# A change to a kernel

A Trainium2 kernel in Tile for eight cores. Each change is traced through the code before it is run; then its result is given, and at the end why.

## The reference

~~~python
import math
import jax, jax.numpy as jnp
from jax import lax
import numpy as np
D_MODEL = 1024
BATCH = 1
SEQ = 2048
DEPTH = 1
CHUNK = 64
Q_BLOCK = 128
HEAD_DIM = 64
D_MIX = D_MODEL
A_HEADS = 8
A_WIDTH = A_HEADS * HEAD_DIM
A_KV_DIM = HEAD_DIM
IDX_HEADS = 4
IDX_DIM = 64
TOPK_MAX = 256
B_HEADS = 8
B_KV_HEADS = 2
B_GROUP = B_HEADS // B_KV_HEADS
B_WIDTH = B_HEADS * HEAD_DIM
WINDOW = 128
WIN_CHUNKS = WINDOW // CHUNK
N_ALIBI = A_HEADS + B_HEADS
ALPHA = (2 * DEPTH) ** 0.25
BETA = (8 * DEPTH) ** -0.25
LN_EPS = 1e-5
SPLITS = (A_WIDTH, A_KV_DIM, A_KV_DIM, A_WIDTH, IDX_HEADS * IDX_DIM, IDX_DIM, IDX_HEADS,
          B_WIDTH, B_KV_HEADS * HEAD_DIM, B_KV_HEADS * HEAD_DIM, B_WIDTH)
IN_COLS = sum(SPLITS)
V_SLICES = (2, 9)
kernel_name = "hybrid_dsa_swa_sink_deepnorm"
def alibi_slopes(n):
    return np.array([2.0 ** (-8.0 * (i + 1) / n) for i in range(n)], dtype=np.float32)
def layer_norm(x, g, b):
    xf = x.astype(jnp.float32)
    mu = jnp.mean(xf, axis=-1, keepdims=True)
    var = jnp.mean(jnp.square(xf - mu), axis=-1, keepdims=True)
    y = (xf - mu) * lax.rsqrt(var + LN_EPS)
    return (y * g.astype(jnp.float32) + b.astype(jnp.float32)).astype(x.dtype)
def sparse_indexed_attention(qa, ka, va, qi, ki, wi, slopes):
    bn, L, _ = qa.shape
    k_top = min(TOPK_MAX, L // 4)
    n_blk = L // Q_BLOCK
    q_b = qa.reshape(bn, n_blk, Q_BLOCK, A_HEADS, HEAD_DIM).transpose(1, 0, 2, 3, 4)
    qi_b = qi.reshape(bn, n_blk, Q_BLOCK, IDX_HEADS, IDX_DIM).transpose(1, 0, 2, 3, 4)
    w_b = wi.reshape(bn, n_blk, Q_BLOCK, IDX_HEADS).transpose(1, 0, 2, 3)
    key_chunk = jnp.arange(L) // CHUNK
    idx_scale = IDX_HEADS ** -0.5 * IDX_DIM ** -0.5
    attn_scale = HEAD_DIM ** -0.5
    slopes = jnp.asarray(slopes)
    def one_block(args):
        blk, q_blk, qi_blk, w_blk = args
        t = blk * Q_BLOCK + jnp.arange(Q_BLOCK)
        t_chunk = t // CHUNK
        dots = jnp.einsum('bqhd,bsd->bqhs', qi_blk, ki).astype(jnp.float32)
        score = jnp.einsum('bqh,bqhs->bqs', w_blk.astype(jnp.float32) * idx_scale,
                           jax.nn.relu(dots))
        visible = key_chunk[None, :] <= t_chunk[:, None]
        score = jnp.where(visible[None], score, -jnp.inf)
        _, idx = lax.top_k(score, k_top)
        k_sel = jax.vmap(lambda kk, ii: kk[ii])(ka, idx)
        v_sel = jax.vmap(lambda vv, ii: vv[ii])(va, idx)
        logits = jnp.einsum('bqhd,bqkd->bqhk', q_blk, k_sel).astype(jnp.float32) * attn_scale
        dist = jnp.abs(t[None, :, None] - idx).astype(jnp.float32)
        logits = logits - slopes[None, None, :, None] * dist[:, :, None, :]
        valid = (idx // CHUNK) <= t_chunk[None, :, None]
        logits = jnp.where(valid[:, :, None, :], logits, -jnp.inf)
        p = jax.nn.softmax(logits, axis=-1).astype(v_sel.dtype)
        return jnp.einsum('bqhk,bqkd->bqhd', p, v_sel)
    out = lax.map(one_block, (jnp.arange(n_blk), q_b, qi_b, w_b))
    return out.transpose(1, 0, 2, 3, 4).reshape(bn, L, A_WIDTH)
def sink_window_attention(qb, kb, vb, sinks, slopes):
    bn, L, _ = qb.shape
    nc = L // CHUNK
    q = qb.reshape(bn, nc, CHUNK, B_KV_HEADS, B_GROUP, HEAD_DIM)
    k = kb.reshape(bn, nc, CHUNK, B_KV_HEADS, HEAD_DIM)
    v = vb.reshape(bn, nc, CHUNK, B_KV_HEADS, HEAD_DIM)
    pad = ((0, 0), (WIN_CHUNKS - 1, 0), (0, 0), (0, 0), (0, 0))
    kp = jnp.pad(k, pad)
    vp = jnp.pad(v, pad)
    k_band = jnp.concatenate([kp[:, j:j + nc] for j in range(WIN_CHUNKS)], axis=2)
    v_band = jnp.concatenate([vp[:, j:j + nc] for j in range(WIN_CHUNKS)], axis=2)
    logits = jnp.einsum('bcqkgd,bcskd->bckgqs', q, k_band).astype(jnp.float32) * HEAD_DIM ** -0.5
    chunk_ids = jnp.arange(nc)[:, None]
    q_pos = chunk_ids * CHUNK + jnp.arange(CHUNK)[None, :]
    k_pos = (chunk_ids - (WIN_CHUNKS - 1)) * CHUNK + jnp.arange(WINDOW)[None, :]
    dist = jnp.abs(q_pos[:, :, None] - k_pos[:, None, :]).astype(jnp.float32)
    sl = jnp.asarray(slopes).reshape(B_KV_HEADS, B_GROUP)
    logits = logits - sl[None, None, :, :, None, None] * dist[None, :, None, None, :, :]
    valid = k_pos >= 0
    logits = jnp.where(valid[None, :, None, None, None, :], logits, -jnp.inf)
    sink = jnp.broadcast_to(sinks.astype(jnp.float32).reshape(1, 1, B_KV_HEADS, B_GROUP, 1, 1),
                            logits.shape[:-1] + (1,))
    p = jax.nn.softmax(jnp.concatenate([logits, sink], axis=-1), axis=-1)[..., :-1]
    out = jnp.einsum('bckgqs,bcskd->bcqkgd', p.astype(v_band.dtype), v_band)
    return out.reshape(bn, L, B_WIDTH)
def hybrid_mixer(x, w_in, w_out, sinks):
    proj = jnp.einsum('bld,dc->blc', x, w_in)
    offsets = [int(o) for o in np.cumsum(SPLITS)[:-1]]
    qa, ka, va, ga, qi, ki, wi, qb, kb, vb, gb = jnp.split(proj, offsets, axis=-1)
    slopes = alibi_slopes(N_ALIBI)
    ya = sparse_indexed_attention(qa, ka, va, qi, ki, wi, slopes[0::2])
    yb = sink_window_attention(qb, kb, vb, sinks, slopes[1::2])
    y = jnp.concatenate([ya * jax.nn.silu(ga), yb * jax.nn.silu(gb)], axis=-1)
    return jnp.einsum('blc,cd->bld', y, w_out)
def setup_float32(seed: int = 0) -> dict:
    key = jax.random.key(0)
    k_x, k_in, k_out, k_sink, k_g, k_b = jax.random.split(key, 6)
    x = jax.random.normal(k_x, (BATCH, SEQ, D_MODEL), jnp.float32)
    col_scale = np.concatenate([np.full((s,), BETA if i in V_SLICES else 1.0, np.float32)
                                for i, s in enumerate(SPLITS)])
    w_in = (jax.random.normal(k_in, (DEPTH, D_MODEL, IN_COLS), jnp.float32)
            * (D_MODEL ** -0.5) * jnp.asarray(col_scale))
    w_out = jax.random.normal(k_out, (DEPTH, D_MIX, D_MODEL), jnp.float32) * (D_MIX ** -0.5) * BETA
    sinks = jax.random.normal(k_sink, (DEPTH, B_HEADS), jnp.float32) * 0.5
    ln_g = 1.0 + 0.02 * jax.random.normal(k_g, (DEPTH, D_MODEL), jnp.float32)
    ln_b = 0.02 * jax.random.normal(k_b, (DEPTH, D_MODEL), jnp.float32)
    return {"x": x, "w_in": w_in, "w_out": w_out, "sinks": sinks, "ln_g": ln_g, "ln_b": ln_b}
def reference_float32(x, w_in, w_out, sinks, ln_g, ln_b):
    for layer in range(DEPTH):
        y = hybrid_mixer(x, w_in[layer], w_out[layer], sinks[layer])
        x = layer_norm(ALPHA * x + y, ln_g[layer], ln_b[layer])
    return x
_drawn_inputs = setup_float32
def setup_float32(seed=0):
    import zlib
    import numpy as np
    out = dict(_drawn_inputs(seed))
    spreads = {}
    factors = {}
    for name, (base, spread) in spreads.items():
        noise = np.random.default_rng([zlib.crc32(name.encode()), seed]).standard_normal(out[name].shape)
        drawn = base * np.exp(spread * noise) if base else spread * noise
        out[name] = __import__('jax').numpy.asarray(drawn.astype(out[name].dtype))
    for name, factor in factors.items():
        out[name] = (out[name] * factor).astype(out[name].dtype)
    return out
def setup_inputs():
    return {k: jnp.asarray(v).astype(jnp.bfloat16) for k, v in setup_float32(0).items()}
def reference(**inputs):
    out = reference_float32(**{k: v.astype(jnp.float32) for k, v in inputs.items()})
    return jax.tree.map(lambda v: v.astype(jnp.bfloat16), out)
~~~

## The kernel

This version passes the check below. Parts that the changes do not touch are left out, as marked.

~~~python
import math
from statistics import NormalDist
import numpy as np
import ml_dtypes
import concourse.bass as bass
import concourse.tile as tile
from concourse import mybir
from concourse.kernels.custom_comms.mesh import tile_mesh_einops_device
from concourse.libnrt import PhysicalAddress, get_dma_mask_from_physical
from concourse.replica_groups import logical_to_physical_core_id
BF = mybir.dt.bfloat16
F32 = mybir.dt.float32
ACTF = mybir.ActivationFunctionType
ALU = mybir.AluOpType
AX = mybir.AxisListType
# ... lines 16 to 28 stand in the diff
    h = v.astype(bf)
    m = (v - h.astype(np.float32)).astype(bf)
    l = (v - h.astype(np.float32) - m.astype(np.float32)).astype(bf)
    return h, m, l
def host_consts():
    ident = np.eye(128, dtype=np.float32)
    perm = np.zeros((128, 128), np.float32)
# ... lines 36 to 41 left out
    T, j = q // 128, q % 128
# ... lines 43 to 45 left out
    alq = np.zeros((8, 8, 8, 256), np.float32)
# ... lines 47 to 51 left out
        th = tt.astype(bf)
        alq[r, 6] = th.astype(np.float32)
        alq[r, 7] = tt - th.astype(np.float32)
    s = np.arange(2048)
    alk = np.zeros((8, 2048), np.float32)
# ... lines 57 to 59 left out
    e2 = np.zeros((8, 128, 8, 2, 8), np.float32)
    sl = np.arange(128)
# ... lines 62 to 67 left out
    eb = np.zeros((8, 128, 2, 4, 8), np.float32)
    for r in range(8):
        for i in range(8):
            d = np.abs(64 + 8 * r + i - sl)
            for hh in range(8):
                eb[r, :, hh // 4, hh % 4, i] = np.exp(-SLB[hh] * d)
    vis = np.zeros((128, 16), np.float32)
# ... lines 75 to 93 stand in the diff
    dgm = np.zeros((72, 128), np.float32)
    dgm[0, 64:] = -1e4
    tsel = np.zeros((128, 128), np.float32)
    tsel[0:2] = EPSZ
    sm = np.tile(np.array([1, -1, 0, 1, 2, 3, 4, 5, 6, 7, 8], np.float32)[None], (128, 1))
    return dict(ident=ident.astype(bf), perm=perm.astype(bf), pal=pal.reshape(128, 256).astype(bf),
                alq=alq.reshape(8, 8, 2048).astype(bf), alk=alk.astype(bf),
                e2=e2.reshape(8, 128, 128).astype(bf), eb=eb.reshape(8, 128, 64).astype(bf),
                vis=vis, tab=tab.reshape(128, 16), tie=tie.astype(bf), tsel=tsel.astype(bf), dgm=dgm.astype(bf), sm=sm)
def kernel(tc, ins, outs):
    nc = tc.nc
    C = {k: nc.inline_tensor(v, name="cst_" + k) for k, v in host_consts().items()}
    x, w_in, w_out = ins["x"][0], ins["w_in"][0], ins["w_out"][0]
    out = outs[0][0]
    ov = out.rearrange("(t c r i) d -> t c i r d", t=2, c=16, r=8, i=8)
    SYNC = mybir.DependencyInfo(mybir.DependencyClass.Sync, mybir.DependencyReason.DATA)
    with (
        tc.sbuf_pool(name="pers", bufs=1) as P,
        tc.sbuf_pool(name="work", bufs=2) as W,
        tc.sbuf_pool(name="work1", bufs=1) as W1,
        tc.psum_pool(name="psa", bufs=2) as PSA,
        tc.psum_pool(name="psl", bufs=2) as PSL,
# ... lines 116 to 122 stand in the diff
            return PSL.tile([128, 2, 512], F32, name="pl")
# ... lines 124 to 171 stand in the diff
        nc.gpsimd.dma_start(out=tsel[:], in_=C["tsel"][:, :])
        dgm = P.tile([72, 128], BF, name="dgm")
        nc.gpsimd.dma_start(out=dgm[:], in_=C["dgm"][:, :])
# ... lines 175 to 186 stand in the diff
                                in_=ins["sinks"][0:1, 4 * kv:4 * kv + 4].broadcast_to([64, 4]))
        lg = P.tile([128, 1024], BF, name="lg")
        lb = P.tile([128, 1024], BF, name="lb")
        nc.gpsimd.dma_start(out=lg[:], in_=ins["ln_g"][0:1, :].broadcast_to([128, 1024]))
        nc.gpsimd.dma_start(out=lb[:], in_=ins["ln_b"][0:1, :].broadcast_to([128, 1024]))
        xkT = early[:, 2048:4096].rearrange("p (k c) -> p k c", k=8)
        xqT = P.tile([128, 8, 256], BF, name="xqT")
        def xpose(src, dst, idn):
            for t in range(2):
# ... lines 196 to 198 left out
                eng = nc.vector.tensor_copy if t == 0 else nc.scalar.copy
                eng(dst[:, :, 128 * t:128 * t + 128], pt)
        def projT(ps, lhs, rhs):
            for k in range(8):
# ... lines 203 to 219 stand in the diff
        projT(ps[:, 0:256], lambda k: w_kb[:, k, 0:128], xkT)
        nc.scalar.copy(S2[:, 0:256], ps[:, 0:256])
        for a in range(2):
            ps = psa()
# ... lines 224 to 226 left out
            for k in range(8):
                nc.tensor.matmul(ps[:, 64:192], lhsT=xkT[:, k, 128 * a:128 * a + 128], rhs=w_kb[:, k, 128:256],
                                 start=(k == 0), stop=(k == 7))
            o = 256 + 196 * a
            nc.vector.tensor_copy(S2[:, o:o + 64], ps[:, 0:64])
# ... lines 232 to 238 stand in the diff
        def vb_blk(c0, kv):
            o = 256 + 196 * (c0 % 2) + 65 + 64 * kv
            return R2[:, c0 // 2, o:o + 64]
        xpose(xq, xqT, perm)
        qi = P.tile([128, 4, 256], BF, name="qi")
# ... lines 244 to 250 left out
        dg = P.tile([128, 2, 4, 128], BF, name="dg")
        for t in range(2):
            ps = psa()
            for k in range(8):
                nc.tensor.matmul(ps[:, 0:4], lhsT=xqT[:, k, 128 * t:128 * t + 128], rhs=w_qi[:, k, 320:324],
                                 start=(k == 0), stop=(k == 7))
# ... lines 257 to 263 stand in the diff
            nc.vector.tensor_scalar(qa[0:64, 2 * m + 1, :], ps[64:128, 0:256], 0.125, None, ALU.mult)
# ... lines 265 to 328 stand in the diff
        ones = P.tile([128, 64], BF, name="ones")
        nc.gpsimd.memset(ones[:], 1.0)
# ... lines 331 to 373 left out
        def window_out(g):
            po = psa()
            pl = psa()
            for u in range(16):
                n = 16 * g + u
                c = cs(n)
                for kv in range(2):
                    if c % 2 == 1:
                        vv = vb_blk((c - 1) // 2, kv)
                    else:
                        vv = vbS[:, c // 2, 64 * kv:64 * kv + 64]
                    nc.tensor.matmul(po[64 * kv:64 * kv + 64, 32 * u:32 * u + 32], lhsT=vv,
                                     rhs=Pb[:, n, 32 * kv:32 * kv + 32], start=True, stop=True, skip_group_check=True)
            for kv in range(2):
                nc.tensor.matmul(pl[64 * kv:64 * kv + 64, :], lhsT=ones[:],
                                 rhs=Pb[:, 16 * g:16 * g + 16, 32 * kv:32 * kv + 32], start=True, stop=True,
                                 skip_group_check=True)
            ls = W1.tile([128, 16, 4, 8], F32, name="ls")
            nc.vector.tensor_tensor(ls[:], pl[:].rearrange("p (c j i) -> p c j i", j=4, i=8),
                                    es[:].unsqueeze(1).unsqueeze(3).broadcast_to([128, 16, 4, 8]), ALU.add)
# ... lines 394 to 413 stand in the diff
            diag = b >= 8 * t
            for g in range(2):
                lv = ps2[:, g, 0:4 * nq].rearrange("p (h q) -> p h q", h=4)
                nc.tensor.matmul(lv, lhsT=R1[0:72, b // 2, 1, 128 * (b % 2):128 * (b % 2) + 128],
                                 rhs=qa[0:72, 4 * g:4 * g + 4, 128 * t:128 * t + nq], start=True, stop=not diag)
                if diag:
                    nc.tensor.matmul(lv[:, :, nq - 8:nq], lhsT=dgm[:],
                                     rhs=ones[0:72, 0:32].rearrange("p (h q) -> p h q", h=4), start=False, stop=True)
# ... lines 422 to 527 stand in the diff
                pt = psbf()
                for b in range(8):
                    nc.tensor.transpose(pt[:, b, :], sel[t][:, 1024 * q + 128 * b:1024 * q + 128 * b + 128], ident[:])
                nc.scalar.copy(mT[t][:, 8 * q:8 * q + 8, :], pt)
        def attn_pv(t, O, b):
            nq = NQ[t][b]
            nb = 8 * t + 8
            V.tensor_tensor(Pv(t, b), Pv(t, b), mT[t][:, b, 0:nq].unsqueeze(1).broadcast_to([128, 8, nq]), ALU.mult)
            for h in range(8):
                nc.tensor.matmul(O[0:nq, h // 4, 65 * (h % 4):65 * (h % 4) + 65], lhsT=Pv(t, b)[:, h, :],
                                 rhs=va_blk(b), start=(b == 0 and h % 4 == 0), stop=(b == nb - 1),
                                 skip_group_check=True)
        every = [nc.dram_tensor("every%d" % t, [7, 128, 1024], BF) for t in range(2)]
        def finish_tile(t, O, cc):
            Ov = O[:, :, 0:260].rearrange("p g (h e) -> p g h e", e=65)
# ... lines 543 to 551 stand in the diff
            yT = W1.tile([128, 4, 128], BF, name="yT")
            nc.scalar.copy(yT[:], pt[:, 0:4, :])
            st = W.tile([128, 2, 6], F32, name="st")
            po = psl()
            for n2 in range(2):
                sl = slice(512 * n2, 512 * n2 + 512)
# ... lines 558 to 563 left out
            mv = W.tile([128, 2], F32, name="mv")
# ... lines 565 to 567 left out
            nc.scalar.activation(rs[:], rs[:], ACTF.Exp, scale=-0.5)
            yn = W1.tile([128, 1024], BF, name="yn")
            V.tensor_scalar(yn[:], po[:].rearrange("p a b -> p (a b)"), mv[:, 0:1], rs[:], ALU.subtract, ALU.mult)
            V.tensor_tensor(yn[:], yn[:], lg[:], ALU.mult)
            yo = W.tile([128, 1024], BF, name="yo")
# ... lines 573 to 578 stand in the diff
                rank = arm.logical % 8
                base = arm.logical - rank
                phys = [logical_to_physical_core_id(base + q, arm.node_id_4) for q in range(8)]
                masks = [get_dma_mask_from_physical(phys[q], phys[0]) for q in range(8)]
                if rank == 0:
                    if t == 0:
                        cc.wait_entry_barrier(synchronizes=[ev])
                    cc.wait_inc(recv, sum(m.bit_count() for m in masks[1:]), acquire=[ev])
                    for c in range(16):
                        nc.sync.dma_start(out=ov[t, 15 - c, :, 1:8, :],
                                          in_=every[t][:, 8 * c:8 * c + 8, :].rearrange("r i d -> i r d"))
                else:
# ... lines 591 to 611 stand in the diff
        def pull(n):
            for _ in range(n):
                f = next(it_bg, None)
# ... lines 615 to 629 stand in the diff
        with tc.collective(replica_groups=GROUP, shared_outs=[e[:, :, :] for e in every], sems=2) as cc:
            for t in range(2):
                mask_T(t)
                O = PSO.tile([128, 2, 512], F32, name="O")
# ... lines 634 to 636 left out
~~~

## The check

Each version is built for the chip and then run in the instruction-level simulator with its race detector on. The run must end, and the outputs must be finite and agree with the reference within bounds. A version can fail by a data race, a semaphore race, a deadlock, NaN or inf, wrong values, a read of memory that it has not written, or a refusal by the build. The simulator fills memory that was never written with NaN and refuses most reads of bytes that still belong to an earlier tile. Tile gives a tile its slot at its first write; tiles of one tag take their slots in the order in which the code first writes them, while other ready work may be reordered; a deadlock over slots is found when the kernel is built. The race detector takes semaphore waits and drains, with what follows from them, as order. Queue order serves between TensorE's matmuls and transposes, except in the row-tile case below; on another engine it does not order a compute instruction's write after an earlier compute instruction's read, whatever the distance. It also counts as data races, when nothing orders them, two engines on one PSUM bank and 32-partition quadrant, reads included; two matmuls from different row tiles of one tiling mode into one bank and quadrant; and two Pool instructions in which different Q7 cores both read or both write the same 16 partitions, the cores being counted from each operand's start partition. A wait on an engine's compute instruction covers its earlier compute instructions. Most reads of SBUF or PSUM bytes last written under another tensor's name are refused, padding included.

## Change 1, to the kernel above

~~~diff
--- before.py
+++ after.py
@@ -16,13 +16,16 @@
 bf = ml_dtypes.bfloat16
 GROUP = [list(range(8))]
 NP = 8
+NBD = 384
+NBA = 2048 - NBD
+PEN = 2.0 ** 60
 GAM = 0.75
 EPSZ = 2.0 ** -100
 DZ = float(-EPSZ * 2050)
 SLOPES = np.array([2.0 ** (-8.0 * (i + 1) / 16) for i in range(16)], dtype=np.float32)
 SLA, SLB = SLOPES[0::2], SLOPES[1::2]
 ALPHA = float(2 ** 0.25)
-NEG = -1e30
+NEG = -1e18
 def input_shard_spec():
     return {}
 def split3(v):
@@ -75,19 +78,19 @@
     for p in range(128):
         vis[p] = np.where(np.arange(16) <= 15 - p // 8, 0.0, NEG)
     nd = NormalDist()
-    tab = np.zeros((128, 2, 8), np.float32)
+    tab = np.zeros((128, 8, 2), np.float32)
     for t in range(2):
         nk = 1024 * (t + 1)
         for p in range(128):
             n = 64 * (16 * t + 15 - p // 8 + 1)
             kr = min(256, n)
-            tg = kr - 3.5
+            tg = kr - 4.0
             ah = 1.01 * math.sqrt(nk / (tg - 1.0) - 1.0)
             al = 1.01 * math.sqrt(max(nk / (n - tg) - 1.0, 0.01))
             z = nd.inv_cdf(1 - kr / n) if kr < n else -3.0
             fh = min(n * (1 - nd.cdf(ah)) - tg, -1.0)
             fl = max(n * (1 - nd.cdf(-al)) - tg, 1.0)
-            tab[p, t] = [z, ah, -al, tg, nk / 2 - tg, -1e29 if n <= 256 else 1e38, fh, fl]
+            tab[p, :, t] = [z, ah, -al, tg, (NBA / 2 if t else 0) - tg, -1e17 if n <= 256 else 1e38, fh, fl]
     tie = np.zeros((2, 2048), np.float32)
     tie[0] = -((s + 1) // 128 * 128)
     tie[1] = -((s + 1) % 128)
@@ -116,7 +119,6 @@
         tc.psum_pool(name="pso", bufs=1) as PSO,
         nc.allow_low_precision("bf16"),
     ):
-        pid = nc.sync.partition_id()
         def psa():
             return PSA.tile([128, 512], F32, name="ps")
         def psl():
@@ -124,48 +126,42 @@
         def psbf():
             t = PSA.tile([128, 512], F32, name="ps")
             return t[:].bitcast(BF).rearrange("p (k c) -> p k c", k=8)
-        ident = P.tile([128, 128], BF, name="ident")
-        perm = P.tile([128, 128], BF, name="perm")
-        nc.sync.dma_start(out=ident[:], in_=C["ident"][:, :])
+        wv = w_in.rearrange("(k p) c -> p k c", p=128)
         early = P.tile([128, 7168], BF, name="early")
         xk = early[:, 0:2048].rearrange("p (a d) -> p a d", a=2)
-        nc.sync.dma_start(out=xk, in_=x[bass.ds(pid * 256, 256), :].rearrange("(a p) d -> p a d", p=128))
-        wv = w_in.rearrange("(k p) c -> p k c", p=128)
         def loadw(name, c0, n, o=None):
             if o is None:
                 tl = P.tile([128, 8, n], BF, name=name)[:]
             else:
                 tl = early[:, o:o + 8 * n].rearrange("p (k c) -> p k c", k=8)
-            nc.sync.dma_start(out=tl, in_=wv[:, :, c0:c0 + n])
-            return tl
-        w_qi = loadw("w_qi", 1152, 324)
-        w_kv = loadw("w_kv", 512, 128, 4096)
-        nc.sync.dma_start(out=perm[:], in_=C["perm"][:, :])
+            return tl, nc.sync.dma_start(out=tl, in_=wv[:, :, c0:c0 + n])
+        w_qi, _ = loadw("w_qi", 1152, 324)
+        w_kv, _ = loadw("w_kv", 512, 128, 4096)
+        pid = nc.scalar.partition_id()
+        nc.scalar.dma_start(out=xk, in_=x[bass.ds(pid * 256, 256), :].rearrange("(a p) d -> p a d", p=128))
+        ident = P.tile([128, 128], BF, name="ident")
+        perm = P.tile([128, 128], BF, name="perm")
+        nc.scalar.dma_start(out=ident[:], in_=C["ident"][:, :])
+        w_kb, _ = loadw("w_kb", 1988, 256, 5120)
         xq = P.tile([128, 2, 1024], BF, name="xq")
         xv = x.rearrange("(t c r i) d -> t r c i d", t=2, c=16, r=8, i=8)
+        nc.scalar.dma_start(out=perm[:], in_=C["perm"][:, :])
         for t in range(2):
-            nc.sync.dma_start(out=xq[:, t, :], in_=xv[t, bass.ds(pid, 1), :, :, :])
-        w_kb = loadw("w_kb", 1988, 256, 5120)
-        big = P.tile([128, 17408], BF, name="big")
-        WOFF = {0: 0, 640: 4096, 1476: 8192, 2244: 12288}
-        def loadbig(c0):
-            v = big[:, WOFF[c0]:WOFF[c0] + 4096].rearrange("p (k c) -> p k c", k=8)
-            return v, nc.sync.dma_start(out=v, in_=wv[:, :, c0:c0 + 512])
-        w_qa, _ = loadbig(0)
-        w_qb, _ = loadbig(1476)
-        w_ga, d_ga = loadbig(640)
-        w_gb, d_gb = loadbig(2244)
-        wo = P.tile([128, 8, 1024], BF, name="wo")
-        d_wo = [nc.sync.dma_start(out=wo[:, 0:4, :], in_=w_out[0:512, :].rearrange("(k p) c -> p k c", p=128))]
-        for kv in range(2):
-            d_wo.append(nc.sync.dma_start(out=wo[64 * kv:64 * kv + 64, 4:8, :],
-                                          in_=w_out[512 + 256 * kv:768 + 256 * kv, :].rearrange("(k p) c -> p k c", p=64)))
+            nc.scalar.dma_start(out=xq[:, t, :], in_=xv[t, bass.ds(pid, 1), :, :, :])
+        e2 = P.tile([128, 8, 16], BF, name="e2")
+        eb = P.tile([128, 64], BF, name="eb")
+        qa = P.tile([128, 8, 256], BF, name="qa")
+        R1 = P.tile([128, 8, 2, 256], BF, name="R1")
+        nc.scalar.dma_start(out=R1[64:72, :, 1, :], in_=C["alk"].rearrange("a (r c) -> a r c", r=8))
+        nc.scalar.dma_start(out=qa[64:72, :, :], in_=C["alq"][bass.ds(pid, 1), :, :].rearrange("o a (h q) -> (o a) h q", h=8))
+        nc.scalar.dma_start(out=e2[:], in_=C["e2"][bass.ds(pid, 1), :, :].rearrange("o p (h c) -> (o p) h c", h=8))
+        nc.scalar.dma_start(out=eb[:], in_=C["eb"][bass.ds(pid, 1), :, :].rearrange("o p c -> (o p) c"))
         pal = P.tile([128, 2, 128], BF, name="pal")
         nc.gpsimd.dma_start(out=pal[:], in_=C["pal"].rearrange("p (a q) -> p a q", a=2))
         vis = P.tile([128, 16], F32, name="vis")
         nc.gpsimd.dma_start(out=vis[:], in_=C["vis"][:, :])
-        tab = P.tile([128, 2, 8], F32, name="tab")
-        nc.gpsimd.dma_start(out=tab[:], in_=C["tab"].rearrange("p (t c) -> p t c", t=2))
+        tab = P.tile([128, 8, 2], F32, name="tab")
+        nc.gpsimd.dma_start(out=tab[:], in_=C["tab"].rearrange("p (c t) -> p c t", t=2))
         sm = P.tile([128, 11], F32, name="sm")
         nc.gpsimd.dma_start(out=sm[:], in_=C["sm"][:, :])
         tsel = P.tile([128, 128], BF, name="tsel")
@@ -175,12 +171,6 @@
         tie = P.tile([128, 2048], BF, name="tie")
         nc.gpsimd.memset(tie[:], 0.0)
         nc.gpsimd.dma_start(out=tie[0:2, :], in_=C["tie"][:, :])
-        e2 = P.tile([128, 8, 16], BF, name="e2")
-        nc.sync.dma_start(out=e2[:], in_=C["e2"][bass.ds(pid, 1), :, :].rearrange("o p (h c) -> (o p) h c", h=8))
-        eb = P.tile([128, 64], BF, name="eb")
-        nc.sync.dma_start(out=eb[:], in_=C["eb"][bass.ds(pid, 1), :, :].rearrange("o p c -> (o p) c"))
-        qa = P.tile([128, 8, 256], BF, name="qa")
-        nc.sync.dma_start(out=qa[64:72, :, :], in_=C["alq"][bass.ds(pid, 1), :, :].rearrange("o a (h q) -> (o a) h q", h=8))
         sk = P.tile([128, 4], BF, name="sk")
         for kv in range(2):
             nc.gpsimd.dma_start(out=sk[64 * kv:64 * kv + 64, :],
@@ -203,17 +193,11 @@
                 nc.tensor.matmul(ps, lhsT=lhs(k), rhs=rhs[:, k, :], start=(k == 0), stop=(k == 7))
         xpose(xk, xkT, ident)
         S1 = P.tile([64, 2, 256], BF, name="S1")
-        R1 = P.tile([128, 8, 2, 256], BF, name="R1")
         nc.gpsimd.memset(R1[64:128, :, 0, :], 0.0)
-        nc.sync.dma_start(out=R1[64:72, :, 1, :], in_=C["alk"].rearrange("a (r c) -> a r c", r=8))
         ps = psa()
         projT(ps[0:64, 0:256], lambda k: w_qi[:, k, 256:320], xkT)
         projT(ps[0:64, 256:512], lambda k: w_kv[:, k, 0:64], xkT)
         s1 = nc.vector.tensor_copy(S1[:].rearrange("p a c -> p (a c)"), ps[0:64, :])
-        tile_mesh_einops_device(tc, R1[0:64].rearrange("p r a c -> p r (a c)"), S1[:].rearrange("p a c -> p (a c)"),
-                                repeat="R p f -> S p R f", replica_groups=GROUP)
-        for d in [d_ga, d_gb] + d_wo:
-            tc.add_manual_dep(d.ins, s1.ins.name, SYNC, reason="bulk loads behind the first exchange")
         S2 = P.tile([128, 648], BF, name="S2")
         R2 = P.tile([128, 8, 648], BF, name="R2")
         ps = psa()
@@ -232,7 +216,12 @@
             nc.vector.tensor_copy(S2[:, o + 65:o + 193], ps[:, 64:192])
             nc.gpsimd.memset(S2[:, o + 64:o + 65], 1.0)
             nc.gpsimd.memset(S2[:, o + 193:o + 196], 0.0)
-        tile_mesh_einops_device(tc, R2[:], S2[:], repeat="R p f -> S p R f", replica_groups=GROUP)
+        with tc.collective(replica_groups=GROUP, shared_outs=[R1[0:64], R2[:]], sems=2) as cg:
+            n1 = cg.remote_dma_broadcast_einops(R1[0:64].rearrange("p r a c -> p r (a c)"), S1[:].rearrange("p a c -> p (a c)"),
+                                                remote_sem=cg.sems[0], repeat="R p f -> S p R f")
+            n2 = cg.remote_dma_broadcast_einops(R2[:], S2[:], remote_sem=cg.sems[1], repeat="R p f -> S p R f")
+            cg.wait_inc(cg.sems[0], n1, acquire=[R1[0:64]])
+            cg.wait_inc(cg.sems[1], n2, acquire=[R2[:]])
         def va_blk(b):
             o = 256 + 196 * (b % 2)
             return R2[:, b // 2, o:o + 65]
@@ -257,7 +246,58 @@
             nc.vector.tensor_copy(wi[:, t, :], ps[:, 0:4])
             for h in range(4):
                 nc.gpsimd.tensor_scalar(dg[:, t, h, :], ident[:], wi[:, t, h:h + 1], None, ALU.mult)
-        for m in range(4):
+        NK = [1024, 2048]
+        Sc = [P.tile([128, NK[t]], F32, name="Sc%d" % t) for t in range(2)]
+        bs = P.tile([128, 2, 4, 6], F32, name="bs")
+        def score(t, sc):
+            R = W.tile([128, 4, 512], BF, name="R")
+            first = None
+            for g in range(2):
+                ps2 = psl()
+                for u in range(2):
+                    mm = nc.tensor.matmul(ps2[:, u, :], lhsT=qi[0:72, 2 * g + u, 128 * t:128 * t + 128],
+                                          rhs=R1[0:72, 2 * sc:2 * sc + 2, 0, :], start=True, stop=True)
+                    first = first or mm
+                if g == 0 or sc % 2 == 1:
+                    nc.scalar.activation(R[:, 2 * g:2 * g + 2, :], ps2[:], ACTF.Relu)
+                else:
+                    nc.vector.tensor_scalar(R[:, 2:4, :], ps2[:], 0.0, None, ALU.max)
+            ps = psa()
+            nc.tensor.matmul(ps[:], lhsT=tsel[:], rhs=tie[:, 512 * sc:512 * sc + 512], start=True, stop=False)
+            for h in range(4):
+                nc.tensor.matmul(ps[:], lhsT=dg[:, t, h, :], rhs=R[:, h, :], start=False, stop=(h == 3))
+            nc.vector.bn_stats(bs[:, t, sc, :], ps[:])
+            vo = sc * 8 - (16 if t == 1 else 0)
+            dst = Sc[t][:, 512 * sc:512 * sc + 512]
+            if vo < 0:
+                nc.scalar.copy(dst, ps[:])
+            else:
+                nc.vector.tensor_tensor(dst.rearrange("p (c s) -> p c s", s=64), ps[:].rearrange("p (c s) -> p c s", s=64),
+                                        vis[:, vo:vo + 8].unsqueeze(2).broadcast_to([128, 8, 64]), ALU.add)
+            return first
+        first = score(1, 0)
+        big = P.tile([128, 16384], BF, name="big")
+        WOFF = {0: 0, 640: 4096, 1476: 8192, 2244: 12288}
+        def behind(d):
+            tc.add_manual_dep(d.ins, first.ins.name, SYNC, reason="bulk loads behind the first exchange")
+        def loadbig(c0):
+            v = big[:, WOFF[c0]:WOFF[c0] + 4096].rearrange("p (k c) -> p k c", k=8)
+            behind(nc.sync.dma_start(out=v, in_=wv[:, :, c0:c0 + 512]))
+            return v
+        w_qa = loadbig(0)
+        w_qb = loadbig(1476)
+        w_ga = loadbig(640)
+        w_gb = loadbig(2244)
+        wo = P.tile([128, 8, 1024], BF, name="wo")
+        behind(nc.sync.dma_start(out=wo[:, 0:4, :], in_=w_out[0:512, :].rearrange("(k p) c -> p k c", p=128)))
+        for kv in range(2):
+            behind(nc.sync.dma_start(out=wo[64 * kv:64 * kv + 64, 4:8, :],
+                                     in_=w_out[512 + 256 * kv:768 + 256 * kv, :].rearrange("(k p) c -> p k c", p=64)))
+        for sc in range(1, 4):
+            score(1, sc)
+        for sc in range(2):
+            score(0, sc)
+        def proj_qa(m):
             ps = psa()
             projT(ps[:, 0:256], lambda k: w_qa[:, k, 128 * m:128 * m + 128], xqT)
             nc.scalar.mul(qa[0:64, 2 * m, :], ps[0:64, 0:256], 0.125)
@@ -265,64 +305,37 @@
         qb = P.tile([128, 32, 2, 4, 8], BF, name="qb")
         nc.gpsimd.memset(qb[0:64, :, 1], 0.0)
         nc.gpsimd.memset(qb[64:128, :, 0], 0.0)
+        def proj_qb(m):
+            ps = psa()
+            projT(ps[:, 0:256], lambda k: w_qb[:, k, 128 * m:128 * m + 128], xqT)
+            for u in range(2):
+                kv, j = (2 * m + u) // 4, (2 * m + u) % 4
+                eng = nc.scalar.mul if u == 0 else nc.vector.tensor_scalar_mul
+                eng(qb[64 * kv:64 * kv + 64, :, kv, j, :],
+                    ps[64 * u:64 * u + 64, 0:256].rearrange("p (c i) -> p c i", i=8), 0.125)
+        gA = P.tile([128, 2, 512], BF, name="gA")
         gB = P.tile([128, 4, 256], BF, name="gB")
-        for j in range(4):
-            ps = psa()
-            for k in range(8):
-                for kv in range(2):
-                    nc.tensor.matmul(ps[64 * kv:64 * kv + 64, 0:256],
-                                     lhsT=w_qb[:, k, 256 * kv + 64 * j:256 * kv + 64 * j + 64], rhs=xqT[:, k, :],
-                                     start=(k == 0), stop=(k == 7), skip_group_check=True)
-            for kv in range(2):
-                sl = slice(64 * kv, 64 * kv + 64)
-                eng = nc.scalar.mul if kv == 0 else nc.vector.tensor_scalar_mul
-                eng(qb[sl, :, kv, j, :], ps[sl, 0:256].rearrange("p (c i) -> p c i", i=8), 0.125)
-        NK = [1024, 2048]
-        Sc = [P.tile([128, NK[t]], F32, name="Sc%d" % t) for t in range(2)]
-        bs = P.tile([128, 2, 4, 6], F32, name="bs")
-        for t in range(2):
-            for sc in range(NK[t] // 512):
-                R = W.tile([128, 4, 512], BF, name="R")
-                for g in range(2):
-                    ps2 = psl()
-                    for u in range(2):
-                        nc.tensor.matmul(ps2[:, u, :], lhsT=qi[0:72, 2 * g + u, 128 * t:128 * t + 128],
-                                         rhs=R1[0:72, 2 * sc:2 * sc + 2, 0, :], start=True, stop=True)
-                    if g == 0:
-                        nc.scalar.activation(R[:, 0:2, :], ps2[:], ACTF.Relu)
-                    else:
-                        nc.vector.tensor_scalar(R[:, 2:4, :], ps2[:], 0.0, None, ALU.max)
-                ps = psa()
-                nc.tensor.matmul(ps[:], lhsT=tsel[:], rhs=tie[:, 512 * sc:512 * sc + 512], start=True, stop=False)
-                for h in range(4):
-                    nc.tensor.matmul(ps[:], lhsT=dg[:, t, h, :], rhs=R[:, h, :], start=False, stop=(h == 3))
-                nc.vector.bn_stats(bs[:, t, sc, :], ps[:])
-                vo = sc * 8 - (16 if t == 1 else 0)
-                dst = Sc[t][:, 512 * sc:512 * sc + 512]
-                if vo < 0:
-                    nc.scalar.copy(dst, ps[:])
-                else:
-                    nc.vector.tensor_tensor(dst.rearrange("p (c s) -> p c s", s=64), ps[:].rearrange("p (c s) -> p c s", s=64),
-                                            vis[:, vo:vo + 8].unsqueeze(2).broadcast_to([128, 8, 64]), ALU.add)
-        gA = P.tile([128, 2, 512], BF, name="gA")
-        def gate(dst, ps, n):
-            th = W1.tile([128, 512], BF, name="th")
-            nc.scalar.activation(th[:, 0:n], ps, ACTF.Tanh, scale=0.5)
-            nc.vector.scalar_tensor_tensor(dst, th[:, 0:n], 1.0, ps, ALU.add, ALU.mult)
-        for t in range(2):
+        def sigm(ps, n):
+            th = W1.tile([128, 512], F32, name="th")
+            nc.scalar.activation(th[:, 0:n], ps, ACTF.Exp, scale=-1.0)
+            nc.gpsimd.tensor_scalar(th[:, 0:n], th[:, 0:n], 1.0, 1.0, ALU.mult, ALU.add)
+            nc.vector.reciprocal(th[:, 0:n], th[:, 0:n])
+            return th
+        def gate_a(t):
             ps = psa()
             for k in range(8):
                 nc.tensor.matmul(ps[:], lhsT=xqT[:, k, 128 * t:128 * t + 128], rhs=w_ga[:, k, :],
                                  start=(k == 0), stop=(k == 7))
-            gate(gA[:, t, :], ps[:], 512)
-        for j in range(4):
-            ps = psa()
-            for k in range(8):
-                for kv in range(2):
-                    nc.tensor.matmul(ps[64 * kv:64 * kv + 64, 0:256],
-                                     lhsT=w_gb[:, k, 256 * kv + 64 * j:256 * kv + 64 * j + 64], rhs=xqT[:, k, :],
-                                     start=(k == 0), stop=(k == 7), skip_group_check=True)
-            gate(gB[:, j, :], ps[:, 0:256], 256)
+            th = sigm(ps[:], 512)
+            nc.vector.tensor_tensor(gA[:, t, :], th[:], ps[:], ALU.mult)
+        def gate_b(m):
+            ps = psa()
+            projT(ps[:, 0:256], lambda k: w_gb[:, k, 128 * m:128 * m + 128], xqT)
+            th = sigm(ps[:, 0:256], 256)
+            for u in range(2):
+                kv, j = (2 * m + u) // 4, (2 * m + u) % 4
+                nc.vector.tensor_tensor(gB[64 * kv:64 * kv + 64, j, :], th[64 * u:64 * u + 64, 0:256],
+                                        ps[64 * u:64 * u + 64, 0:256], ALU.mult)
         def cs(n):
             return 15 - n if n < 16 else 47 - n
         Pb = P.tile([128, 32, 64], BF, name="Pb")
@@ -394,20 +407,21 @@
             rc = W1.tile([128, 512], F32, name="rc")
             nc.vector.reciprocal(rc[:], ls[:].rearrange("p c j i -> p (c j i)"))
             tmp = W1.tile([128, 512], F32, name="tmp")
-            nc.vector.scalar_tensor_tensor(tmp[:], po[:], 0.5, rc[:], ALU.mult, ALU.mult)
+            nc.vector.scalar_tensor_tensor(tmp[:], po[:], 1.0, rc[:], ALU.mult, ALU.mult)
             nc.gpsimd.tensor_tensor(yB[:, 16 * g:16 * g + 16],
                                     tmp[:].rearrange("p (c j i) -> p c j i", j=4, i=8),
                                     gB[:, :, 128 * g:128 * g + 128].rearrange("p j (c i) -> p c j i", i=8), ALU.mult)
-        BIGP = P.tile([128, 17408], BF, name="big")
+        PB = [P.tile([128, 7168], BF, name="early"), P.tile([128, 16384], BF, name="big")]
         NQ = [[128 - 16 * max(0, b - 8 * t) for b in range(8 * t + 8)] for t in range(2)]
-        off, o = {}, 0
+        off = {}
         for t in range(2):
+            o = 0
             for b in range(8 * t + 8):
                 off[t, b] = o
                 o += 8 * NQ[t][b]
         def Pv(t, b):
             nq = NQ[t][b]
-            return BIGP[:, off[t, b]:off[t, b] + 8 * nq].rearrange("p (h q) -> p h q", h=8)
+            return PB[t][:, off[t, b]:off[t, b] + 8 * nq].rearrange("p (h q) -> p h q", h=8)
         def attn_exp(t, b):
             nq = NQ[t][b]
             ps2 = psl()
@@ -422,106 +436,110 @@
             nc.scalar.activation(Pv(t, b).rearrange("p (g h) q -> p g (h q)", g=2), ps2[:, :, 0:4 * nq], ACTF.Exp)
             if b >= 8 * t:
                 nc.gpsimd.tensor_tensor(Pv(t, b)[:, :, nq - 16:nq], Pv(t, b)[:, :, nq - 16:nq], e2[:], ALU.mult)
+        I32 = mybir.dt.int32
         junkd = P.tile([128, 1024], BF, name="junkd")
         junka = P.tile([128, 2048], BF, name="junka")
         zc = P.tile([128, 4], F32, name="zc")
+        nc.gpsimd.memset(zc[:, 0:1], 0.0)
+        nc.gpsimd.memset(zc[:, 1:2], DZ)
         nc.gpsimd.memset(zc[:, 2:3], 1e-36)
         nc.gpsimd.memset(zc[:, 3:4], 1e-5)
-        nc.gpsimd.memset(zc[:, 0:1], 0.0)
-        nc.gpsimd.memset(zc[:, 1:2], DZ)
-        LH = [P.tile([128, 2, 2], F32, name="LH%d" % t) for t in range(2)]
-        X = [[P.tile([128, 2], F32, name="X%d%d" % (t, u)) for u in range(2)] for t in range(2)]
-        E = [P.tile([128, 2], F32, name="E%d" % t) for t in range(2)]
-        sc_ = [P.tile([128, 16], F32, name="sc%d" % t) for t in range(2)]
-        mk = [P.tile([128, 4], mybir.dt.int32, name="mk%d" % t) for t in range(2)]
         V = nc.vector
-        def count_dve(t, thr, f):
-            cnt = sc_[t][:, 0:1]
-            V.tensor_scalar(junkd[:], Sc[t][:, 0:1024], thr, None, ALU.is_ge, ALU.add, accum_out=cnt)
-            return lambda: V.tensor_scalar(f, cnt, tab[:, t, 3:4], None, ALU.subtract)
-        def count_act(t, thr, f):
-            ca = sc_[t][:, 1:2]
-            n = NK[t]
-            nc.scalar.activation(junka[:, 0:n], Sc[t][:], ACTF.Sign, bias=thr, scale=-1.0, accum_out=ca)
-            return lambda: V.tensor_scalar(f, ca, -0.5, tab[:, t, 4:5], ALU.mult, ALU.add)
-        def count(t, thr, f):
-            return (count_dve if t == 0 else count_act)(t, thr, f)
-        def search_init(t):
-            S_, L = sc_[t], LH[t]
-            lin, mv, sg, f2 = S_[:, 2:5], S_[:, 5:7], S_[:, 7:8], S_[:, 8:10]
-            nch = NK[t] // 512
-            V.bn_aggr(mv, bs[:, t, 0:nch, :])
-            nc.scalar.activation(sg, mv[:, 1:2], ACTF.Ln, bias=zc[:, 2:3])
+        TT = V.tensor_tensor
+        def st(name, shape, dt=F32):
+            return P.tile([128] + shape, dt, name=name)[:]
+        LH = st("LH", [2, 2, 2])
+        X = [st("X%d" % u, [2, 2]) for u in range(2)]
+        E = st("E", [2, 2])
+        cA, cD, cS, uB = (st("c%d" % u, [1]) for u in range(4))
+        d_, w_, e_, c1, c2 = (st("s%d" % u, [2]) for u in range(5))
+        m2, m3 = st("m2", [2, 2], I32), st("m3", [2], I32)
+        nc.gpsimd.memset(LH[:, 0, 0, :], DZ)
+        nc.gpsimd.memset(LH[:, 1, 0, :], 0.0)
+        nc.gpsimd.memset(E, 100.0)
+        def count(thr, f):
+            nc.scalar.activation(junka[:, 0:NBA], Sc[1][:, NBD:2048], ACTF.Sign, bias=thr(1), scale=-1.0, accum_out=cS)
+            V.tensor_scalar(junkd[:], Sc[0][:], thr(0), None, ALU.is_ge, ALU.add, accum_out=cA)
+            V.tensor_scalar(junkd[:, 0:NBD], Sc[1][:, 0:NBD], thr(1), None, ALU.is_ge, ALU.add, accum_out=cD)
+            TT(f[:, 0:1], cA, tab[:, 4, 0:1], ALU.add)
+            TT(uB, cD, tab[:, 4, 1:2], ALU.add)
+            V.scalar_tensor_tensor(f[:, 1:2], cS, -0.5, uB, ALU.mult, ALU.add)
+        def interpolate(dst):
+            TT(d_, LH[:, 0, 1, :], LH[:, 1, 1, :], ALU.subtract)
+            TT(w_, LH[:, 1, 0, :], LH[:, 0, 0, :], ALU.subtract)
+            V.reciprocal(d_, d_)
+            TT(w_, w_, LH[:, 0, 1, :], ALU.mult)
+            TT(w_, w_, d_, ALU.mult)
+            TT(dst, w_, LH[:, 0, 0, :], ALU.add)
+        def search_stats():
+            mv, sg, lin = st("mv", [2, 2]), st("sg", [2]), st("lin", [3, 2])
+            for t in range(2):
+                V.bn_aggr(mv[:, t, :], bs[:, t, 0:NK[t] // 512, :])
+            nc.scalar.activation(sg, mv[:, :, 1], ACTF.Ln, bias=zc[:, 2:3])
             nc.scalar.activation(sg, sg, ACTF.Exp, scale=0.5)
-            V.tensor_scalar(lin, tab[:, t, 0:3], sg, mv[:, 0:1], ALU.mult, ALU.add)
-            count(t, zc[:, 0:1], f2[:, 0:1])()
-            count(t, zc[:, 1:2], f2[:, 1:2])()
-            V.tensor_copy(L[:, 0, 0:1], zc[:, 1:2])
-            V.tensor_copy(L[:, 0, 1:2], f2[:, 1:2])
-            V.tensor_copy(L[:, 1, 0:1], zc[:, 0:1])
-            V.tensor_copy(L[:, 1, 1:2], f2[:, 0:1])
-            pm, nm = mk[t][:, 0:1], mk[t][:, 1:2]
-            V.tensor_scalar(pm, f2[:, 0:1], 0.0, None, ALU.is_gt)
-            V.tensor_scalar(nm, f2[:, 1:2], 0.0, None, ALU.is_lt)
-            hp, ln = S_[:, 10:12], S_[:, 12:14]
-            V.tensor_copy(hp[:, 0:1], lin[:, 1:2])
-            V.tensor_copy(hp[:, 1:2], tab[:, t, 6:7])
-            V.tensor_copy(ln[:, 0:1], lin[:, 2:3])
-            V.tensor_copy(ln[:, 1:2], tab[:, t, 7:8])
-            tmpH = S_[:, 14:16]
-            V.tensor_copy(tmpH, L[:, 0, :])
-            V.copy_predicated(L[:, 0, :], pm.broadcast_to([128, 2]), L[:, 1, :])
-            V.copy_predicated(L[:, 1, :], pm.broadcast_to([128, 2]), hp)
-            V.copy_predicated(L[:, 1, :], nm.broadcast_to([128, 2]), tmpH)
-            V.copy_predicated(L[:, 0, :], nm.broadcast_to([128, 2]), ln)
-            nxt(t, X[t][0][:, 0:1])
-            w, c1, c2 = S_[:, 0:1], S_[:, 1:2], S_[:, 5:6]
-            V.tensor_scalar(w, L[:, 1, 0:1], L[:, 0, 0:1], 0.05, ALU.subtract, ALU.mult)
-            V.tensor_tensor(c1, L[:, 0, 0:1], w, ALU.add)
-            V.tensor_tensor(c2, L[:, 1, 0:1], w, ALU.subtract)
-            V.tensor_scalar(c1, lin[:, 0:1], c1, c2, ALU.max, ALU.min)
-            V.tensor_tensor(mk[t][:, 2:3], pm, nm, ALU.max)
-            V.copy_predicated(X[t][0][:, 0:1], mk[t][:, 2:3], c1)
-            V.memset(E[t][:], 100.0)
-        def nxt(t, dst):
-            L, S_ = LH[t], sc_[t]
-            d_, w = S_[:, 6:7], S_[:, 7:8]
-            V.tensor_scalar(d_, L[:, 0, 1:2], L[:, 1, 1:2], None, ALU.subtract)
-            V.tensor_scalar(w, L[:, 1, 0:1], L[:, 0, 0:1], L[:, 0, 1:2], ALU.subtract, ALU.mult)
-            V.reciprocal(d_, d_)
-            V.tensor_scalar(dst, w, d_, L[:, 0, 0:1], ALU.mult, ALU.add)
-        def step_count(t, it):
-            x_ = X[t][it % 2]
-            fin = count(t, x_[:, 0:1], x_[:, 1:2])
-            return fin
-        def step_update(t, it, fin):
-            x_ = X[t][it % 2]
-            L = LH[t]
-            V.tensor_scalar(L[:, :, 1], L[:, :, 1], GAM, None, ALU.mult)
-            fin()
-            m2 = mk[t][:, 0:2]
+            TT(lin, tab[:, 0:3, :], sg.unsqueeze(1).broadcast_to([128, 3, 2]), ALU.mult)
+            TT(lin, lin, mv[:, :, 0].unsqueeze(1).broadcast_to([128, 3, 2]), ALU.add)
+            HP, LN = st("HP", [2, 2]), st("LN", [2, 2])
+            V.tensor_copy(HP[:, 0, :], lin[:, 1, :])
+            V.tensor_copy(HP[:, 1, :], tab[:, 6, :])
+            V.tensor_copy(LN[:, 0, :], lin[:, 2, :])
+            V.tensor_copy(LN[:, 1, :], tab[:, 7, :])
+            return lin, HP, LN
+        def search_init(lin, HP, LN):
+            count(lambda t: zc[:, 0:1], LH[:, 1, 1, :])
+            count(lambda t: zc[:, 1:2], LH[:, 0, 1, :])
+            pm, nm, L0 = st("pm", [2], I32), st("nm", [2], I32), st("L0", [2, 2])
+            def b2(m):
+                return m.unsqueeze(1).broadcast_to([128, 2, 2])
+            V.tensor_scalar(pm, LH[:, 1, 1, :], 0.0, None, ALU.is_gt)
+            V.tensor_scalar(nm, LH[:, 0, 1, :], 0.0, None, ALU.is_le)
+            V.tensor_copy(L0, LH[:, 0])
+            V.copy_predicated(LH[:, 0], b2(pm), LH[:, 1])
+            V.copy_predicated(LH[:, 1], b2(pm), HP)
+            V.copy_predicated(LH[:, 1], b2(nm), L0)
+            V.copy_predicated(LH[:, 0], b2(nm), LN)
+            TT(pm, pm, nm, ALU.max)
+            TT(c2, LH[:, 1, 0, :], LH[:, 0, 0, :], ALU.subtract)
+            V.tensor_scalar(c2, c2, 0.05, None, ALU.mult)
+            TT(c1, LH[:, 0, 0, :], c2, ALU.add)
+            TT(c2, LH[:, 1, 0, :], c2, ALU.subtract)
+            TT(c1, c1, lin[:, 0, :], ALU.max)
+            TT(c1, c1, c2, ALU.min)
+            interpolate(X[0][:, 0, :])
+            V.copy_predicated(X[0][:, 0, :], pm, c1)
+        def search_pass(it):
+            x_, xn = X[it % 2], X[(it + 1) % 2]
+            f = x_[:, 1, :]
+            count(lambda t: x_[:, 0, t:t + 1], f)
             if it < NP - 1:
-                V.tensor_scalar(m2, sm[:, 0:2], x_[:, 1:2], 0.0, ALU.mult, ALU.is_gt)
-                V.copy_predicated(L[:], m2.unsqueeze(2).broadcast_to([128, 2, 2]), x_[:].unsqueeze(1).broadcast_to([128, 2, 2]))
-                nxt(t, X[t][(it + 1) % 2][:, 0:1])
-            e_ = sc_[t][:, 10:11]
-            V.tensor_scalar(e_, x_[:, 1:2], 0.5, x_[:, 1:2], ALU.add, ALU.mult)
-            V.tensor_scalar(mk[t][:, 2:3], e_, 20.0, None, ALU.is_le)
-            V.copy_predicated(E[t][:], mk[t][:, 2:3].broadcast_to([128, 2]), x_[:])
+                V.tensor_scalar(m2[:, 0, :], f, 0.0, None, ALU.is_gt)
+                V.tensor_scalar(m2[:, 1, :], f, 0.0, None, ALU.is_le)
+                V.copy_predicated(LH, m2.unsqueeze(2).broadcast_to([128, 2, 2, 2]),
+                                  x_.unsqueeze(1).broadcast_to([128, 2, 2, 2]))
+                interpolate(xn[:, 0, :])
+            TT(e_, f, f, ALU.mult)
+            V.tensor_scalar(m3, e_, 16.0, None, ALU.is_le)
+            V.copy_predicated(E, m3.unsqueeze(1).broadcast_to([128, 2, 2]), x_)
+            if it < NP - 2:
+                V.tensor_scalar(LH[:, :, 1, :], LH[:, :, 1, :], GAM, None, ALU.mult)
         sel = [P.tile([128, NK[t]], BF, name="sel%d" % t) for t in range(2)]
         mT = [P.tile([128, 8 * t + 8, 128], BF, name="mT%d" % t) for t in range(2)]
+        Wt = [P.tile([128, NK[t]], F32, name="Wt%d" % t) for t in range(2)]
+        cat = P.tile([128, 2, 9], F32, name="cat")
+        nE = st("nE", [2])
+        def extract_pen():
+            V.tensor_scalar(nE, E[:, 0, :], -PEN, None, ALU.mult)
+            for t in range(2):
+                pen = Wt[t][:]
+                nc.scalar.activation(pen, Sc[t][:], ACTF.Relu, bias=nE[:, t:t + 1], scale=PEN)
+                (V if t == 0 else nc.gpsimd).tensor_tensor(Wt[t][:], Sc[t][:], pen, ALU.subtract)
         def extract(t):
-            n = NK[t]
-            cat = P.tile([128, 9], F32, name="cat%d" % t)
-            nc.scalar.activation(junka[:, 0:n], Sc[t][:], ACTF.Sign, bias=E[t][:, 0:1], scale=-1.0)
-            Wt = P.tile([128, 2048], F32, name="Wt")
-            V.scalar_tensor_tensor(Wt[:, 0:n], junka[:, 0:n], 1e32, Sc[t][:], ALU.mult, ALU.min)
-            V.max(cat[:, 1:9], Wt[:, 0:n])
-            V.tensor_copy(cat[:, 0:1], E[t][:, 0:1])
-            jj, T, o9 = sc_[t][:, 0:1], sc_[t][:, 1:2], sc_[t][:, 2:11]
-            V.tensor_scalar(jj, E[t][:, 1:2], -1.0, 3.5, ALU.mult, ALU.add)
-            V.scalar_tensor_tensor(o9, sm[:, 2:11], jj, cat[:], ALU.is_equal, ALU.mult, accum_out=T)
-            V.tensor_tensor(T, T, tab[:, t, 5:6], ALU.min)
+            V.max(cat[:, t, 1:9], Wt[t][:])
+            V.tensor_copy(cat[:, t, 0:1], E[:, 0, t:t + 1])
+            jj, T, o9 = st("jj%d" % t, [1]), st("T%d" % t, [1]), st("o9%d" % t, [9])
+            V.tensor_scalar(jj, E[:, 1, t:t + 1], -1.0, 4.0, ALU.mult, ALU.add)
+            V.scalar_tensor_tensor(o9, sm[:, 2:11], jj, cat[:, t, :], ALU.is_equal, ALU.mult, accum_out=T)
+            TT(T, T, tab[:, 5, t:t + 1], ALU.min)
             V.tensor_scalar(sel[t][:], Sc[t][:], T, None, ALU.is_ge)
         def mask_T(t):
             for q in range(t + 1):
@@ -543,9 +561,9 @@
             rl = W.tile([128, 2, 4], F32, name="rl")
             V.reciprocal(rl[:], Ov[:, :, :, 64])
             ya = W1.tile([128, 2, 4, 64], F32, name="ya")
-            V.tensor_tensor(ya[:], Ov[:, :, :, 0:64], rl[:].unsqueeze(3).broadcast_to([128, 2, 4, 64]), ALU.mult)
+            TT(ya[:], Ov[:, :, :, 0:64], rl[:].unsqueeze(3).broadcast_to([128, 2, 4, 64]), ALU.mult)
             yg = W.tile([128, 512], BF, name="yg")
-            V.scalar_tensor_tensor(yg[:], ya[:].rearrange("p g h e -> p (g h e)"), 0.5, gA[:, t, :], ALU.mult, ALU.mult)
+            V.scalar_tensor_tensor(yg[:], ya[:].rearrange("p g h e -> p (g h e)"), 1.0, gA[:, t, :], ALU.mult, ALU.mult)
             pt = psbf()
             for k in range(4):
                 nc.tensor.transpose(pt[:, k, :], yg[:, 128 * k:128 * k + 128], ident[:])
@@ -573,6 +591,8 @@
             V.tensor_tensor(yo[:], yn[:], lb[:], ALU.add)
             ship(t, yo, cc)
         def ship(t, yo, cc):
+            for c in range(16):
+                nc.sync.dma_start(out=ov[t, 15 - c, :, 0, :], in_=yo[8 * c:8 * c + 8, :])
             recv = cc.sems[t]
             ev = every[t][:, :, :]
             for arm in tc.SwitchCoreId([mybir.EngineType.Pool, mybir.EngineType.SP], n=512):
@@ -591,21 +611,25 @@
                     to = PhysicalAddress.from_phys(phys[0], node_id=arm.node_id_4)
                     cc.remote_dma(every[t][rank - 1, :, :], yo[:], remote_sem=recv, pid=to.pnc, routing_id=to.rid,
                                   dma_engine_mask=masks[rank])
-            for c in range(16):
-                (nc.sync if c % 2 else nc.scalar).dma_start(out=ov[t, 15 - c, :, 0, :], in_=yo[8 * c:8 * c + 8, :])
         yBT = [P.tile([128, 4, 128], BF, name="yBT%d" % t) for t in range(2)]
         def wfin(t):
             nc.gpsimd.tensor_copy(yBT[t][:].rearrange("p j (c i) -> p j c i", i=8),
                                   yB[:, 16 * t:16 * t + 16].rearrange("p c j i -> p j c i"))
+        for m in range(4):
+            proj_qa(m)
+        for m in range(4):
+            proj_qb(m)
+        sst = search_stats()
         bg = []
         for g in range(4):
             bg.append(lambda g=g: window_logits(g))
-        bg.insert(2, window_first)
+            bg.append(lambda g=g: gate_b(g))
+        bg.insert(4, window_first)
+        bg += [lambda: gate_a(0), lambda: gate_a(1)]
         for b in range(8):
             bg.append(lambda b=b: attn_exp(0, b))
         for g in range(2):
-            bg.append(lambda g=g: window_out(g))
-            bg.append(lambda g=g: wfin(g))
+            bg.append(lambda g=g: (window_out(g), wfin(g)))
         for b in range(16):
             bg.append(lambda b=b: attn_exp(1, b))
         it_bg = iter(bg)
@@ -615,15 +639,12 @@
                 if f is None:
                     return
                 f()
-        search_init(0)
-        search_init(1)
-        pull(3)
+        search_init(*sst)
+        pull(6)
         for it in range(NP):
-            f0 = step_count(0, it)
-            f1 = step_count(1, it)
-            step_update(0, it, f0)
+            search_pass(it)
             pull(3)
-            step_update(1, it, f1)
+        extract_pen()
         extract(0)
         extract(1)
         pull(99)
~~~

### Trace

1. Hunks in order.
   - Constants: `NBD=384`, `NBA=1664`, `PEN=2^60`, NEG -1e30 → -1e18.
   - `tab` becomes [8,2], with integer `tg`.
   - Loads: `pid` and its DMAs move to the scalar queue. Big weights move later, `big` becomes 16384 columns.
   - The two mesh calls become one `tc.collective` with `sems=2`.
   - `score()` replaces the loop, and `score(1,0)` anchors the bulk loads.
   - `proj_qb`, `gate_a`, `gate_b` change; sigmoid is by Exp, so 0.5 becomes 1.0.
   - `PB` reuses tags `early` and `big`.
   - The search runs both tiles together in [128,2] operands; extraction uses `Wt`.
   - Own-row output DMAs go ahead of the switch, and the background list is reordered.

2. Loads. `early` holds xk 0:2048, xkT 2048:4096, w_kv 4096:5120, w_kb 5120:7168: exact. Every printed DMA that uses `pid` is now on `nc.scalar`, where `pid` is read. `ident` and `perm` are written before `xpose`. `loadw` returns a pair and all three callers unpack it. `tsel`, `tie`, `vis`, `qi` and `dg` are written before `score(1, 0)`.

3. Collective. Does either half wait on itself? S1 and S2 are complete before the block. `n1` counts on `cg.sems[0]`, `n2` on `cg.sems[1]`, and each is waited once with its own `acquire`. The Trainium skill warns that DMAs in flight sharing a semaphore let a count pass early; two streams here have two semaphores. Remote writes touch `R1[0:64]` and `R2`; local writes to R1 are `R1[64:128, :, 0]` by memset and `R1[64:72, :, 1]` by DMA, on other partitions or columns. The helper's ready handshake is not printed; nothing shown contradicts it.

4. `behind`. Each bulk DMA depends on `first`, the first matmul of `score(1,0)`, which needs R1 and so `wait_inc`. Does the exchange need any bulk load? S1 and S2 come from w_qi, w_kv and w_kb, none of them behind. There is no cycle. `first = first or mm` keeps the first trip.

5. Reused tags. Is `PB[1]` a slot trap, as `P.tile(... name="big")` is called before the gates read w_ga and w_gb? The slot goes at first write. In `bg`, indices 0-8 hold logits, gate_b and window_first, 9-10 gate_a, 11-18 attn_exp(0), 19-20 window_out, 21-36 attn_exp(1). The first write to the new `big` is item 21, after the last reader at 10; w_qa and w_qb are read before the list. The new `early` is written first at item 11, after every xkT, w_kv and w_kb reader. Sizes: t=0 uses 8*(128+112+...+16)=4608 of 7168; t=1 uses 8192+4608=12800 of 16384. Offsets restart at 0 per t, in separate tiles.

6. Projections. With m=2, u=0: head 4, kv=1, j=0, so ps[0:64] goes to qb[64:128, :, 1, 0]. With m=3, u=1: head 7, kv=1, j=3. The weight columns 128m match the head pair. In `gate_b` the inputs are th (SBUF) and ps (PSUM), both at 64u: one PSUM tensor input, legal for VectorE. In `sigm` the Pool op works on `th` in SBUF only. ScalarE and VectorE accesses to ps are ordered by Tile. x·sigmoid(x) is silu, so the removed 0.5 is consistent in both `finish_tile` and `window_out`.

7. Count. For t=0: f = cA - tg. For t=1: 384 columns by is_ge and 1664 by Sign; cS sums sign(thr-s), so the count there is 832 - cS/2, and `tab[4]` is 832 - tg. Correct. `junka[:, 0:1664]` and `junkd[:, 0:384]` fit.

8. Bracket. `LH[:, side, (x,f), t]`: low starts at DZ, high at 0, memset before use; f values come from the two counts. pm: low ← high, high ← HP; nm: high ← old low (L0 copied first), low ← LN. So fL>0 and fH≤0, and d_ cannot be zero. `m2[:,0]` is f>0, `m2[:,1]` f≤0, so exactly one side is replaced. GAM is applied after interpolation; the other endpoint is again 0.75 of its value when the next trip updates. On trip 7 LH is not used; on trip 6 `it < NP-2` is false and trip 7 needs none. E is written from x_ where f²≤16.

9. Extraction. k=256 gives tg=252; count=252+f, the needed rank below E is 4-f, in 0..8, matching `sm[:, 2:11]`. Slot 0 is E itself. pen = Relu(PEN·S - PEN·E): S below E stays, S above falls by 2^60·(S-E). For S-E about 1e-7 the drop is about 1e11. Masked -1e18 times 2^60 is about -1.2e36, finite in fp32; the old -1e30 would have overflowed, hence the new NEG. The threshold -1e17 for n≤256 stays above NEG and below real scores.
   Tie cluster: gaps of 2^-100 become 2^-40, below remaining cluster values (at least about -2^-89), so they sink. Could they still beat negative scores? Only if E sits on DZ to within about 2^-60 while the target is negative, which needs f(DZ)=0 or nearly so; a rare row at most. An E equal to a score would also spoil one row, equally rare.
   Convergence in eight passes cannot be evaluated by hand; bracket and damping remain close to the earlier ones.

10. Names. Inside `finish_tile`, `st = W.tile(...)` is local, so the helper `st` is not overwritten. P tags c0-c3, s0-s4, jj0, T0, o90 are distinct; `mv` in P and in W are different pools.

11. Space. Printed P tiles: early 14336, big 32768, wo 16384, Wt 12288, Sc 12288, R2 10368, R1 8192, sel and mT 6144 each, w_qi 5184, the rest bring P near 180800 if vbS is 4096. W is about 12500, W1 13312: near 206600 of about 212,800. Some tiles are in left-out lines, so the total is not exact; growth is +4096 (Wt) +1024 (th) -2048 (big) plus small tiles. PSUM: 2+4+2 banks, unchanged.

12. `ship`. The own-row DMAs read `yo` after its write; they target r index 0, rank 0's gather targets 1:8: disjoint. In `extract_pen`, ScalarE writes Wt then VectorE or Pool updates it in place at identical addresses, all from partition 0.

13. Weighing. No certain fault was met. The riskiest access is the first write into the reused `big`, closed by item 21 following gate_a at 9-10 in `bg`. Remaining doubt lies in search convergence, tight space and the helper's unseen handshake. The forecast is a pass.

Verdict before the run: it passes the check (chance of passing: 75 in 100).

### Result

The version passed the check.

## Why change 1 passed

A near version produced NaN or inf:

~~~text
concourse.bass_interp.WorkerFailure: Worker process crashed during simulation: 1 (exit code 1), 2 (exit code 1), 3 (exit code 1), 4 (exit code 1), 5 (exit code 1), 6 (exit code 1), 7 (exit code 1), 8 (exit code 1)
Worker 1 raised bass_rust.NonfiniteError: dt.float32@Sc0_333_set:[[1024, 128], [1, 1024]]_scaled_and_biased has 61440 nonfinite elements, 46.875%
(The other workers' errors are in this exception's `raised`, and on stderr.)
~~~

From that version to this one:

~~~diff
--- before.py
+++ after.py
@@ -19,5 +19,5 @@
 NBD = 384
 NBA = 2048 - NBD
-PEN = 2.0 ** 83
+PEN = 2.0 ** 60
 GAM = 0.75
 EPSZ = 2.0 ** -100
@@ -26,5 +26,5 @@
 SLA, SLB = SLOPES[0::2], SLOPES[1::2]
 ALPHA = float(2 ** 0.25)
-NEG = -1e30
+NEG = -1e18
 def input_shard_spec():
     return {}
@@ -91,5 +91,5 @@
             fh = min(n * (1 - nd.cdf(ah)) - tg, -1.0)
             fl = max(n * (1 - nd.cdf(-al)) - tg, 1.0)
-            tab[p, :, t] = [z, ah, -al, tg, (NBA / 2 if t else 0) - tg, -1e29 if n <= 256 else 1e38, fh, fl]
+            tab[p, :, t] = [z, ah, -al, tg, (NBA / 2 if t else 0) - tg, -1e17 if n <= 256 else 1e38, fh, fl]
     tie = np.zeros((2, 2048), np.float32)
     tie[0] = -((s + 1) // 128 * 128)
@@ -493,5 +493,5 @@
                 return m.unsqueeze(1).broadcast_to([128, 2, 2])
             V.tensor_scalar(pm, LH[:, 1, 1, :], 0.0, None, ALU.is_gt)
-            V.tensor_scalar(nm, LH[:, 0, 1, :], 0.0, None, ALU.is_lt)
+            V.tensor_scalar(nm, LH[:, 0, 1, :], 0.0, None, ALU.is_le)
             V.tensor_copy(L0, LH[:, 0])
             V.copy_predicated(LH[:, 0], b2(pm), LH[:, 1])
~~~

The place most likely to break is the penalty in `extract_pen`: `nc.scalar.activation(pen, Sc[t][:], ACTF.Relu, bias=nE[:, t:t + 1], scale=PEN)`. The Trainium skill (ScalarE) gives `func(scale * in + bias)` with the affine in fp32, so Relu comes too late to save an overflowing product. The deciding rule is the fp32 range (about 3.4e38), and the message shows the simulator checks this intermediate.

Hidden keys carry NEG. With `NEG = -1e18` and `PEN = 2.0 ** 60` (about 1.15e18) the product is about -1.15e36, finite. With `-1e30` and `2.0 ** 83` (about 9.7e24) it is about -9.7e54, hence -inf.

The count fits exactly. In Sc0, rows of group p//8 = g have g hidden chunks of 64 keys, so 8 * 64 * (0+...+15) = 61440 of 131072, or 46.875 %. Only hidden keys overflowed, so the bias `nE` was finite. The cutoff moves along: `-1e17` stays above NEG, so rows with n <= 256 still drop hidden keys.

In the kernel before the change, `scale=-1.0` kept -1e30 finite, and the factor 1e32 met only signs. What a chip does with the -inf is not run.

The trace in hindsight. The forecast was right. Step 9 decided it: it multiplied NEG by PEN, got about -1.2e36, and named the overflow that NEG = -1e30 would bring. One figure in the trace is false: step 11 puts W at about 12500, but with `bufs=2` the tiles R, yg and yo alone take 2 * (4096 + 1024 + 2048) = 14336 bytes per partition, so on the step's other figures the total is near 208400, still under about 212,800. The pass settles, for the simulator, the doubts on convergence in eight passes, on the space total and on the ready handshake. Step 3 (the handshake) rested on a helper that is not printed, and step 11 (the total, with an assumed vbS size) on left-out lines. Step 9 left convergence unevaluated.

To carry over. When a mask sentinel goes through a ScalarE activation with a new scale, multiply the largest masked magnitude by the scale and test it against the fp32 range before the function is applied; check that cutoffs paired with the sentinel move with it.
